# A change to a kernel

A Trainium2 kernel in raw Bass. Each change is traced through the code before it is run; then its result is given, and at the end why.

## The inputs

From the reference program:

~~~python
D_MODEL = 2048
BATCH = 1
SEQ = 256
DEPTH = 2
N_MIXERS = 2
HEAD_DIM = 128
MIX_WIDTH = D_MODEL
N_MEM_HEADS = 4
N_MIX_HEADS = (MIX_WIDTH - N_MEM_HEADS * HEAD_DIM) // HEAD_DIM
N_KV_GROUPS = 2
HEADS_PER_GROUP = N_MIX_HEADS // N_KV_GROUPS
N_MEM = 256
Q_BLOCK = 128
CMP_LEN = 32
CMP_STRIDE = 16
CMP_HIDDEN = 2 * HEAD_DIM
SEL_BLOCK = 64
N_SEL = 16
WINDOW = 512
N_BRANCH = 3
D_FF = 5632
CONV_WIDTH = 3
ROPE_THETA = 10000.0
NORM_EPS = 1e-6
SB_COLS = 3 * N_MIX_HEADS * HEAD_DIM + N_MEM_HEADS * HEAD_DIM
NSA_COLS = (N_MIX_HEADS * HEAD_DIM + 6 * N_KV_GROUPS * HEAD_DIM
            + N_BRANCH * N_MIX_HEADS + N_MEM_HEADS * HEAD_DIM)
kernel_name = "hybrid_stickbreak_nsa_memory_convffn"
_drawn_inputs = setup_inputs
def setup_inputs(seed: int = 0) -> dict:
    key = jax.random.key(seed)
    ks = jax.random.split(key, 16)
    f32 = jnp.float32
    n_sb = len(range(0, DEPTH, N_MIXERS))
    n_nsa = len(range(1, DEPTH, N_MIXERS))
    def normal(k, shape, scale):
        return jax.random.normal(k, shape, f32) * scale
    positions = (jax.random.randint(ks[2], (BATCH, 1), 0, 4096, dtype=jnp.int32)
                 + jnp.arange(SEQ, dtype=jnp.int32)[None, :])
    return {
        "x": normal(ks[0], (BATCH, SEQ, D_MODEL), 1.0),
        "mem": normal(ks[1], (BATCH, N_MEM, D_MODEL), 1.0),
        "positions": positions,
        "norm_g": 1.0 + normal(ks[3], (DEPTH, 5, D_MODEL), 0.05),
        "w_in_sb": normal(ks[4], (n_sb, D_MODEL, SB_COLS), D_MODEL ** -0.5),
        "w_in_nsa": normal(ks[5], (n_nsa, D_MODEL, NSA_COLS), D_MODEL ** -0.5),
        "cmp_pe": normal(ks[6], (n_nsa, 2, CMP_LEN, HEAD_DIM), 0.1),
        "cmp_w1": normal(ks[7], (n_nsa, 2, CMP_LEN * HEAD_DIM, CMP_HIDDEN), (CMP_LEN * HEAD_DIM) ** -0.5),
        "cmp_w2": normal(ks[8], (n_nsa, 2, CMP_HIDDEN, HEAD_DIM), CMP_HIDDEN ** -0.5),
        "w_mem_kv": normal(ks[9], (DEPTH, D_MODEL, 2 * N_MEM_HEADS * HEAD_DIM), D_MODEL ** -0.5),
        "w_o": normal(ks[10], (DEPTH, MIX_WIDTH, D_MODEL), MIX_WIDTH ** -0.5),
        "w_ffn_gate": normal(ks[11], (DEPTH, D_MODEL, D_FF), D_MODEL ** -0.5),
        "w_ffn_up": normal(ks[12], (DEPTH, D_MODEL, D_FF), D_MODEL ** -0.5),
        "ffn_conv_w": normal(ks[13], (DEPTH, CONV_WIDTH, D_FF), CONV_WIDTH ** -0.5),
        "ffn_conv_b": normal(ks[14], (DEPTH, D_FF), 0.01),
        "w_ffn_down": normal(ks[15], (DEPTH, D_FF, D_MODEL), D_FF ** -0.5),
    }
def setup_inputs(seed=0):
    import zlib
    import numpy as np
    out = dict(_drawn_inputs(seed))
    spreads = {}
    factors = {'ffn_conv_b': 7.036}
    for name, (base, spread) in spreads.items():
        noise = np.random.default_rng([zlib.crc32(name.encode()), seed]).standard_normal(out[name].shape)
        drawn = base * np.exp(spread * noise) if base else spread * noise
        out[name] = __import__('jax').numpy.asarray(drawn.astype(out[name].dtype))
    for name, factor in factors.items():
        out[name] = (out[name] * factor).astype(out[name].dtype)
    return out
~~~

## The kernel

This version passes the check below. Parts that the changes do not touch are left out, as marked.

~~~python
from contextlib import ExitStack, contextmanager
import numpy as np
import concourse.bass as bass
from concourse import mybir
F32 = mybir.dt.float32
F32R = mybir.dt.float32r
BF16 = mybir.dt.bfloat16
I32 = mybir.dt.int32
ACT = mybir.ActivationFunctionType
ALU = mybir.AluOpType
AX_X = mybir.AxisListType.X
P = 128
T = 256
D = 2048
DT = D // P
DFF = 5632
FT = DFF // P
HEADS, MEM_HEADS, GROUPS = 12, 4, 2
# ... lines 19 to 34 left out
C_FREQ, C_SIGN, C_EPS, C_HALFPI = (4 * P + k for k in range(4))
# ... lines 36 to 38 left out
class At:
    def __init__(self, base, step=0):
        self.base, self.step = base, step
    def __call__(self, i, k=0):
        return self.base + k if i is None or not self.step else i * self.step + (self.base + k)
    def slot(self, k=0):
        return (self.base + k) % RING
    def landings(self, i, k=0):
        first = 16 * ((self.base + k) // RING + 1)
        return first if i is None or not self.step else i * (16 * self.step // RING) + first
class Slot:
    def __init__(self, prev=None, w=None, chunk=None, pieces=None, operand=None, gate=None, order=None,
                 before=(), after=(), react=(), hooks=None, pair=None):
        self.w, self.chunk, self.pieces = w, chunk, pieces
        self.c = self.n = None
        self.operand = operand
        self.prev = prev
        self.gate = gate
# ... lines 57 to 62 stand in the diff
    plan = []
    state = {"c": 0, "n": 0}
    def add(rounds, slots):
        chunks, pieces = len(slots), sum(len(s.pieces) for s in slots)
        if rounds:
            assert chunks % 2 == 0 and pieces % RING == 0
        for s in slots:
            s.c = At(state["c"], chunks if rounds else 0)
            s.n = At(state["n"], pieces if rounds else 0)
            state["c"] += 1
            state["n"] += len(s.pieces)
            s.ahead = range(LEAD if state["n"] > len(s.pieces) else 0, RING)
            s.rest = range(RING, len(s.pieces) + LEAD)
            if s.pair == "first":
# ... lines 77 to 82 stand in the diff
        plan.append((rounds, slots))
    for l in range(2):
        last = None if l == 0 else ("memv", (0, At(3)))
        k0 = Slot(w=f"mem{l}", chunk=At(0), pieces=K16, operand=f"amem{l}", prev=last)
        v0 = Slot(w=f"mem{l}", chunk=At(1), pieces=K16, operand=f"amem{l}", prev=("memk", (l, At(0))))
        if l == 0:
            k0.react, k0.gate = [("feed", 0)], ("h", 0, 0)
            v0.react = [("feed", 1)]
            k0.pair, v0.pair = "first", "second"
        else:
            k0.after, k0.react, k0.gate = [("vT", At(3))], [("feed", 2)], ("h", 1, None)
            v0.react = [("vcopy", (0, 3, At(3))), ("feed", 3)]
        add(None, [k0, v0])
        add(3, [
            Slot(w=f"mem{l}", chunk=At(2, 2), pieces=K16, operand=f"amem{l}", prev=("memv", (l, At(0, 1))),
                 after=[("vT", At(4 * l, 1))]),
            Slot(w=f"mem{l}", chunk=At(3, 2), pieces=K16, operand=f"amem{l}", prev=("memk", (l, At(1, 1))),
# ... lines 100 to 102 left out
    for g in range(MEM_HEADS):
        extra.setdefault(g + 1, ([], []))[0].append(("memA", g))
        extra.setdefault(g + 2, ([], []))[0].append(("memB", g))
        extra.setdefault(g + 2, ([], []))[1].append(("memA", g))
        extra.setdefault(g + 3, ([], []))[0].append(("memC", g))
        extra.setdefault(g + 3, ([], []))[1].append(("memB", g))
        extra.setdefault(g + 4, ([], []))[1].append(("memC", g))
    rank = {"memC": 0, "memB": 1, "memA": 2}
# ... lines 111 to 113 left out
        after, react = extra.get(k, ([], []))
        return ordered(after), ordered(react)[::-1]
    slots = []
    for g in range(MEM_HEADS):
        after, react = memory_steps(g)
        slots.append(Slot(w="in0", chunk=At(g), pieces=K16, operand="h", after=after, react=react,
                          prev=("memv", (1, At(3))) if g == 0 else ("qm", g - 1)))
    slots[0].after = [("vT", At(7))] + slots[0].after
    slots[0].gate, slots[0].react = ("h", 2, 1), [("feed", 4)]
    slots[1].react = [("vcopy", (1, 3, At(7)))] + slots[1].react
# ... lines 124 to 130 left out
        s.after = s.after + [("stick" + "ABC"[j], (At(0), 0))]
# ... lines 132 to 134 left out
    slots = []
    for h in range(2):
        p, q = h % 2, (h + 1) % 2
        before, this = (At(2 + h - 1, 2), q), None
# ... lines 139 to 144 left out
        s.w, s.chunk, s.pieces, s.operand = "in0", At(10 + j, 6), K16, "h"
# ... lines 146 to 149 left out
        first.gate = ("o", l)
# ... lines 151 to 153 left out
        add(7, [Slot(w=f"out{l}", chunk=At(2 + k, 2), pieces=K16, operand="o", prev=("y", (l, 1, At(1 + k, 2))))
                for k in range(2)])
    def ffn(l):
# ... lines 157 to 165 left out
        add(None, [
            Slot(w=f"down{l}", chunk=At(0), pieces=K44, operand="mid", prev=("up", (l, At(FT - 1))),
                 gate=("mid", l)),
# ... lines 169 to 180 left out
        Slot(prev=("qkv", ("v", 1)), react=[("stickC", (At(10), 0)), ("stickA", h11), ("stickB", h11), ("stickC", h11)],
             hooks={8: [("stickA", h11)], 10: [("stickB", h11)], 11: [("stickC", h11)]}),
        Slot(prev=("y", (0, 1, At(0)))))
# ... lines 184 to 189 left out
    slots = []
# ... lines 191 to 197 left out
        s.after, s.react = [], []
        slots.append(s)
    slots[0].before, slots[0].gate = [("post", 1)], ("h", 4, 3)
    slots[0].react = [("post", 1), ("feed", 6)]
    slots[0].pair, slots[1].pair = "first", "second"
# ... lines 203 to 221 left out
    for s in slots:
        mem = [x for x in s.after if x[0] in rank]
        s.after = [x for x in s.after if x[0] not in rank] + ordered(mem)
        mem = [x for x in s.react if x[0] in rank]
        s.react = [x for x in s.react if x[0] not in rank] + ordered(mem)[::-1]
# ... lines 227 to 237 left out
        Slot(prev=kinds[-1], before=[("nsaC", 9), ("nsaB", 10)],
             react=[("nsaA", 10), ("nsaB", 9), ("nsaE", 10), ("nsaC", 8), ("nsaS", 10), ("nsaB", 10), ("nsaC", 9),
                    ("nsaA", 11), ("nsaE", 11), ("nsaC", 10), ("nsaS", 11), ("nsaB", 11), ("nsaC", 11)],
             hooks={8: [("nsaC", 10), ("nsaA", 11)], 10: [("nsaB", 11), ("nsaC", 11)]}),
        Slot(prev=("y", (1, 1, At(0)))))
# ... lines 243 to 250 left out
    def done(self, ins, meanwhile=None):
        ins.then_inc(self.sem, 1)
        self.n += 1
        if meanwhile:
            meanwhile()
        self.eng.wait_ge(self.sem, self.value())
# ... lines 257 to 262 left out
class Filler:
# ... lines 264 to 268 left out
    def all(self):
        while self.left:
            self()
# ... lines 272 to 275 left out
def ends_product(s):
    return bool(s.before) and s.before[0][0] == "post"
def tiles_in(s, j):
    return s.pieces[j] if j < len(s.pieces) else PIECE
def source(s, i, j):
# ... lines 281 to 284 left out
def build(nc, A):
    with ExitStack() as ctx:
# ... lines 287 to 306 left out
        root = sb("root", [P, T])
        rpost = sb("rpost", [P, T])
        rx = sb("rx", [P, T])
        vtmp, rmem = acc, sq1
        with ExitStack() as over:
            sq = sb("sq", [P, 4, T], F32, over)
        with ExitStack() as over:
            gp = sb("gp", [P, T + 8], F32, over)
# ... lines 315 to 328 left out
        (_, _, _, _, qm_0, pm_0, ptm_0, q2, k2, vT2, vtok, ab, ex, ln, rl, sp, aw) = region([
            ("o_b", [P, DT, 2, T], F32R), ("memT_b", [P, DT, T], F32), ("km0_b", [P, MEM_HEADS, T], F32),
            ("vm0_b", [P, 2, MEM_HEADS, P], F32), ("qm_0", [P, MEM_HEADS, T], F32), ("pm_0", [P, 2, T], F32),
            ("ptm_0", [P, 2, T], F32), ("q2", [P, 2, T], F32), ("k2", [P, 2, T], F32), ("vT2", [P, 2, T], F32),
            ("vtok", [P, 2, P], F32), ("ab", [P, 384], F32), ("ex", [P, 384], F32), ("ln", [P, 384], F32),
            ("rl", [P, 384], F32), ("sp", [P, 384], F32), ("aw", [P, 384], F32)])
# ... lines 335 to 354 left out
        guard = sb("guard", [P, 8])
# ... lines 356 to 364 left out
        SA, SB, TA, TB, OB, XB = (bank(n) for n in ("SA", "SB", "TA", "TB", "OB", "XB"))
        landed = [sem(f"landed{k}") for k in range(RING)]
        hi_done, lo_done, piece_done = sem("hi_done"), sem("lo_done"), sem("piece_done")
        cross_done, evac_done = sem("cross_done"), sem("evac_done")
        s_gains = sem("s_gains")
        s_memq = [sem(f"s_mem{k}") for k in range(4)]
        s_x, s_small = sem("s_x"), sem("s_small")
        s_l1, s_spill = sem("s_l1"), sem("s_spill")
        s_out = sem("s_out")
        dve_step, act_step, pool_step = sem("dve_step"), sem("act_step"), sem("pool_step")
        sq_ready, sq_read = sem("sq_ready"), sem("sq_read")
        post_stat, root_ready, xn_ready = sem("post_stat"), sem("root_ready"), sem("xn_ready")
        hh_ready, h_done = sem("hh_ready"), sem("h_done")
        rpost_ready, rx_ready, yn_ready = sem("rpost_ready"), sem("rx_ready"), sem("yn_ready")
# ... lines 379 to 397 left out
        def col(c):
            return cst[:, c:c + 1]
# ... lines 400 to 403 left out
        SMALL = 16 * 3
        ROOT_S, ROOT_P = (1, 2, 4, 6, 8), (3, 5, 7, 9)
        FEEDS = [
# ... lines 407 to 412 left out
        STATS = [sum(bool(f[5]) for f in FEEDS[:k]) for k in range(len(FEEDS))]
# ... lines 414 to 419 left out
        for rounds, slots in PLAN:
# ... lines 421 to 427 left out
        def _(sp):
            def load(s, i, j):
                k = s.n.slot(j)
                if s.n.base + j >= RING:
                    sp.wait_ge(lo_done, s.n(i, j - RING + 1))
                c, off, kt = source(s, i, j)
                w = A[s.w]
                src = (w[c] if isinstance(c, int) else w[bass.ds(c, 1)].rearrange("o p k n -> (o p) k n"))
                src = src[:, off:off + kt, :].rearrange("p k n -> p (k n)")
                sp.dma_start(raw[k][:, 0:kt * P], src).then_inc(landed[k], 16)
            def layer1_loads():
                sp.wait_ge(piece_done, L0_DOWN_END)
                sp.wait_ge(s_spill, 32)
                sp.dma_start(km1b[:], A["spill_k"]).then_inc(s_l1, 16)
                sp.dma_start(vm1b[:], A["spill_v"]).then_inc(s_l1, 16)
                sp.dma_start(w2[:], A["cmp_w2"]).then_inc(s_l1, 16)
                sp.dma_start(pe[:], A["cmp_pe"]).then_inc(s_l1, 16)
                sp.dma_start(ra[:].bitcast(I32), A["positions"]).then_inc(s_l1, 16)
            def memory_quarter(q):
                sp.dma_start(memT[:, 4 * q:4 * q + 4, :], A["memT"][:, 4 * q:4 * q + 4, :]).then_inc(s_memq[q], 16)
            for rounds, slots in PLAN:
                def body(i):
                    for s in slots:
                        for j in range(len(s.pieces)):
                            load(s, i, j)
                            if s.n.base + j == 0:
                                memory_quarter(0)
# ... lines 455 to 464 stand in the diff
                else:
                    body(None)
            for j in range(DT // 2):
                sp.wait_ge(xn_ready, (3 * DT) // 2 + j + 1)
                sp.dma_start(A["out"][:, 2 * j:2 * j + 2, :], x[:, 2 * j:2 * j + 2, :]).then_inc(s_out, 16)
            sp.wait_ge(s_out, 16 * DT // 2)
        @block.tensor
        def _(pe_):
# ... lines 473 to 475 left out
            def stats(k, c):
                if (k, c) == (0, 0):
                    pe_.wait_ge(s_small, SMALL)
                pe_.wait_ge(sq_ready, DT * k + c + 1)
                mm(SB[:, T:2 * T], ones, sq[:, c % 4, :], start=c == 0, stop=c == DT - 1,
                   skip_group_check=True).then_inc(sq_read, 1)
            def post(k):
                pe_.wait_ge(acc_done, (DT - 1) * (k + 1))
                mm(SB[:, 0:T], ones, acc[:], start=True, stop=False, skip_group_check=True)
                pe_.wait_ge(yt_read, DT * (k + 1))
                mm(SB[:, 0:T], ones, sq1[:], start=False, stop=True, skip_group_check=True).then_inc(post_stat, 1)
            def transposes_of_v(s, i, u, src):
                pe_.wait_ge(evac_done, s.c(i))
                if u.base >= 1:
                    pe_.wait_ge(x_read, u(i))
                tr(XB[:, 0:P], src[:, 0:P], ident)
                tr(XB[:, P:2 * P], src[:, P:2 * P], ident).then_inc(x_written, 1)
            def stickA(s, i, a):
# ... lines 494 to 499 left out
            def stickB(s, i, a):
# ... lines 501 to 504 left out
                add(SA[:, T:T + P], neg_l, sp[:, T:T + P], False).then_inc(c_ready, 1)
            def stickC(s, i, a):
# ... lines 507 to 509 left out
                pe_.wait_ge(o_done, hd(i, 0 if hd.base == 0 else MEM_HEADS)) if hd.base else None
                add(OB[:, 0:T], vtok[:, 0, :], aw[:, 0:T], True, False)
                add(OB[:, P:T], vtok[:, 1, :], aw[:, T:T + P], False).then_inc(pv_ready, 1)
            def memA(s, i, g):
                l, k = divmod(g, MEM_HEADS)
                pe_.wait_ge(evac_done, s.c(i))
# ... lines 516 to 520 left out
            def memB(s, i, g):
# ... lines 522 to 534 left out
            def gatesT(s, i, u):
                pe_.wait_ge(evac_done, s.c(i))
# ... lines 537 to 594 left out
            def gemm(s, i):
                if s.c.base >= 2:
                    pe_.wait_ge(evac_done, s.c(i, -1))
# ... lines 598 to 605 left out
                if s.gate and s.gate[0] == "mid":
                    pe_.wait_ge(mid_done, FT * s.gate[1] + FT - 1)
                for j, kts in enumerate(s.pieces):
                    pe_.wait_ge(lo_done, s.n(i, j + 1))
                    for _ in range(kts):
# ... lines 611 to 613 left out
                        if s.gate:
                            if s.gate[0] == "h":
                                pe_.wait_ge(h_done, DT * s.gate[1] + kt + 1)
                            elif s.gate[0] == "o" and kt < HEADS:
                                pe_.wait_ge(o_done, 16 * s.gate[1] + MEM_HEADS + kt + 1)
                            elif s.gate[0] == "mid" and kt == FT - 1:
                                pe_.wait_ge(mid_done, FT * (s.gate[1] + 1))
# ... lines 621 to 633 left out
            def gemm_pair(s, i, s2):
                act = dest[s.operand]
                piece, k = 0, 0
                for half, kts in enumerate(s.pieces):
                    for kt in range(k, k + kts):
                        for b, chunk in enumerate((s, s2)):
                            if kt == k:
                                pe_.wait_ge(lo_done, s.n(i, piece + b + 1))
                            if kt == 0 and chunk.c.base >= 2:
                                pe_.wait_ge(evac_done, chunk.c(i, -1))
                            if b == 0:
                                pe_.wait_ge(h_done, DT * s.gate[1] + kt + 1)
# ... lines 646 to 655 left out
            for rounds, slots in PLAN:
                def body(i):
                    for s in slots:
                        for step, a in s.before:
                            steps[step](s, i, a)
                        if s.pair:
                            if s.pair == "first":
                                gemm_pair(s, i, slots[slots.index(s) + 1])
                        else:
                            gemm(s, i)
                        for step, a in s.after:
                            steps[step](s, i, a)
# ... lines 668 to 672 left out
            post(3)
        @block.scalar
        def _(act_):
            act = nc.scalar.activation
            me = Steps(act_, act_step)
            act_.dma_start(gains[:], A["gains"]).then_inc(s_gains, 16)
            act_.wait_ge(s_gains, 16)
            def round_piece(s, i, j):
                k, kt = s.n.slot(j), tiles_in(s, j)
                act_.wait_ge(landed[k], s.n.landings(i, j))
                if s.n.base + j >= RING:
                    act_.wait_ge(piece_done, s.n(i, j - RING + 1))
                act(hi[k][:, 0:kt * P], raw[k][:, 0:kt * P], ACT.Copy).then_inc(hi_done, 1)
# ... lines 686 to 691 stand in the diff
            def square_root(src):
                act(root[:], src, ACT.Sqrt, bias=col(C_EPS), scale=1.0 / D).then_inc(root_ready, 1)
            def feed(f, fill):
                src, l, gain, dst, tiles, squares, after = FEEDS[f]
                t = memT if src == "mem" else x
                tiles, squares = list(tiles), list(squares)
                def arrived(c):
# ... lines 699 to 705 stand in the diff
                    if n < len(tiles):
                        c = tiles[n]
                        arrived(c)
                        act(dest[dst][:, c, 0, :], t[:, c, :], ACT.Copy, scale=gains[:, l, gain, c:c + 1])\
                            .then_inc(hh_ready, 1)
                    if n < len(squares):
                        c = squares[n]
                        seen = DT * STATS[f] + c
                        arrived(c)
                        if seen >= 4:
                            act_.wait_ge(sq_read, seen - 3)
                        act(sq[:, c % 4, :], t[:, c, :], ACT.Square).then_inc(sq_ready, 1)
                    if n % 4 == 3:
# ... lines 719 to 734 stand in the diff
                hd, p = a
                act_.wait_ge(z_ready, hd(i, 1))
                me.done(act(ab[:], SA[:, 0:384], ACT.Abs, scale=SCALE))
                nc.scalar.sem_inc(abs_ready, 1)
                me.done(act(ex[:], ab[:], ACT.Exp, scale=-1.0))
                act(ln[:], ex[:], ACT.Ln, bias=1.0).then_inc(ln_ready, 1)
            def stickB(i, a):
                hd, p = a
                act_.wait_ge(c_ready, hd(i, 1))
                act(aw[:], SA[:, 0:384], ACT.Exp, scale=SCALE).then_inc(a_ready, 1)
            def memA(i, g):
                act_.wait_ge(mb_ready, g + 1)
                for t in range(2):
                    m = act(pms[g // MEM_HEADS][:, t, :], SB[:, t * T:(t + 1) * T], ACT.Exp, bias=nb[:, t:t + 1],
                            scale=SCALE, accum_out=sums[:, t:t + 1])
                    m.then_inc(me_ready, 1)
            def memB(i, g):
                act_.wait_ge(mt_ready, g + 1)
                act(ptms[g // MEM_HEADS][:].rearrange("p a t -> p (a t)"), TA[:, :], ACT.Copy).then_inc(mpt_ready, 1)
            def trig():
                act_.wait_ge(red_ready, 1)
                act(sinT[:], rb[:], ACT.Sin).then_inc(trig_ready, 1)
                me.done(act(us[:], rb[:], ACT.Abs))
                act(cosT[:], us[:], ACT.Sin, scale=-1.0, bias=col(C_HALFPI)).then_inc(trig_ready, 1)
            def blocks(a):
                k, n = a
                act_.wait_ge(blkf_ready, n)
                act(blk[k][:, :, 0, :], (blkf0, blkf1)[k][:], ACT.Copy).then_inc(blkh_ready, 1)
            def hidden(k):
                act_.wait_ge(hid_ready, k + 1)
                act(ehid[:, 0, :], hid[:, k % 2, :], ACT.Exp, scale=-1.0).then_inc(hexp_ready, 1)
            def gates():
                act_.wait_ge(x_written, 25)
                act(eg[:], XB[:, 0:T].rearrange("p (t c) -> p t c", t=2)[:, :, 0:36], ACT.Exp, scale=-1.0)\
                    .then_inc(gexp_ready, 1)
            def nsaE(i, hd):
                act_.wait_ge(nb_ready, hd + 1)
                spans = [(ps_c[:, 0, 0:NC], SA[:, 384:384 + NC]), (ps_c[:, 1, 0:NC], SA[:, 400:400 + NC]),
                         (ps_s[:, 0:P], SA[:, 0:P]), (ps_s[:, P:384], SA[:, P:384]),
                         (ps_w[:, 0:P], SB[:, 0:P]), (ps_w[:, P:384], SB[:, P:384])]
                for k, (dst, src) in enumerate(spans):
                    act(dst, src, ACT.Exp, bias=nb[:, k:k + 1], scale=SCALE, accum_out=sums[:, k:k + 1])\
                        .then_inc(ne_ready, 1)
            def nsaB(i, hd):
                act_.wait_ge(nt_ready, hd + 1)
                act(pt_s[:], TA[:, 0:384], ACT.Copy).then_inc(npt_act, 1)
            def silu(l, f, i):
# ... lines 782 to 788 stand in the diff
                def body(i):
                    for s in slots:
                        fill = Filler(round_piece, s, i)
                        feeds = any(step == "feed" for step, _ in s.react)
                        if s.prev:
                            take_cross(s, i)
                            if ends_product(s):
# ... lines 796 to 803 stand in the diff
                        if not feeds:
                            fill.all()
# ... lines 806 to 816 stand in the diff
                        body(i)
                else:
                    body(None)
            take_cross(None, None)
            last_square(3)
            post(3)
        @block.vector
        def _(dve):
            tt, ts, stt = nc.vector.tensor_tensor, nc.vector.tensor_scalar, nc.vector.scalar_tensor_tensor
            me = Steps(dve, dve_step)
            dve.wait_ge(s_gains, 16)
            def split_piece(s, i, j):
                k, kt = s.n.slot(j), tiles_in(s, j)
                dve.wait_ge(hi_done, s.n(i, j + 1))
                tt(lo[k][:, 0:kt * P], raw[k][:, 0:kt * P], hi[k][:, 0:kt * P].bitcast(F32), ALU.subtract)\
                    .then_inc(lo_done, 1)
            def split_out(dst, k, src):
                def part(n):
                    return dst[:, k, n, :] if isinstance(k, int) else \
                        dst[:, bass.ds(k, 1), n, :].rearrange("p o t -> p (o t)")
                me.done(ts(part(0), src, 1.0, None, ALU.mult))
                return tt(part(1), src, part(0).bitcast(F32), ALU.subtract)
            def take(s, i, fill):
                kind, a = s.prev if s is not None else ("y", (1, 3, At(DT - 1)))
                c = s.c(i) if s is not None else CHUNKS
# ... lines 842 to 850 stand in the diff
                    scaled(vtmp[:], rmem)
                elif kind == "qm":
                    scaled(qms[0 if s.w == "in0" else 1][:, a, :], rx)
                elif kind == "qkv":
                    scaled({"q": q2, "k": k2, "v": vT2}[a[0]][:, a[1], :], rx)
                elif kind == "v":
                    j = GROUPS * a[0] + a[1]
                    if j:
                        dve.wait_ge(x_written, 20 + j)
                    scaled(vtmp1[:], rx)
                elif kind == "vc":
                    scaled(vc[:, a, :], rx)
                elif kind == "gates":
                    scaled(gt[:], rx)
                elif kind == "rope":
# ... lines 866 to 869 left out
                    tt(ub[:], main, cr, ALU.add).then_inc(rope_in, 1)
                    half = P // 2
                    tt(us[0:half], gb[b][half:P, 0:T], cross[half:P, b, :], ALU.add).then_inc(rope_in, 1)
                    tt(us[half:P], gb[b][0:half, 0:T], cross[0:half, b, :], ALU.add).then_inc(evac_done, 1)
                elif kind == "hid":
                    me.done(tt(hid[:, a % 2, :], gb[b][:, 0:2 * NC], cross[:, b, 0:2 * NC], ALU.add), fill)
                    nc.vector.sem_inc(evac_done, 1)
                    nc.vector.sem_inc(hid_ready, 1)
                    fill.all()
                    dve.wait_ge(hexp_ready, a + 1)
                    me.done(ts(ehid[:, 1, :], ehid[:, 0, :], 1.0, None, ALU.add))
                    me.done(nc.vector.reciprocal(ehid[:, 2, :], ehid[:, 1, :]))
                    tt(hs[:, a // 2, a % 2, :], hid[:, a % 2, :], ehid[:, 2, :], ALU.mult).then_inc(hs_ready, 1)
                elif kind == "y":
# ... lines 884 to 886 left out
                    p = c.base % 2
                    if n + c.base >= 1:
                        dve.wait_ge(yt_read, cc + n)
                    me.done(tt(yt[:, p, :], main, cr, ALU.add))
                    nc.vector.sem_inc(evac_done, 1)
                    nc.vector.sem_inc(yt_ready, 1)
                    me.done(ts(one(y, cc), yt[:, p, :], gains[:, l, gain, bass.ds(cc, 1)], None, ALU.mult))
                elif kind == "gate":
# ... lines 895 to 903 stand in the diff
                    me.done(ts(cv[:, 0, :], gp[:, 0:T], tap(0), tap(3), ALU.mult, ALU.add))
                    me.done(stt(cv[:, 1, :], gp[:, 1:T + 1], tap(1), cv[:, 0, :], ALU.mult, ALU.add))
                    stt(cv[:, 2, :], gp[:, 2:T + 2], tap(2), cv[:, 1, :], ALU.mult, ALU.add).then_inc(conv_ready, 1)
                elif kind == "up":
                    l, f = a[0], a[1](i)
                    me.done(tt(up[:], main, cr, ALU.add), fill)
                    nc.vector.sem_inc(evac_done, 1)
                    fill.all()
                    dve.wait_ge(sgr_ready, f + (FT * l + 1))
                    me.done(tt(up[:], up[:], sgr[:], ALU.mult))
                    split_out(mid, f, up[:]).then_inc(mid_done, 1)
            rope_seen = [0]
            def feed(f, fill):
                src, l, gain, dst, tiles, squares, after = FEEDS[f]
                t, d = (memT if src == "mem" else x), dest[dst]
                def low(n):
                    c = tiles[n]
                    dve.wait_ge(hh_ready, FED[f] + n + 1)
                    stt(d[:, c, 1, :], t[:, c, :], gains[:, l, gain, c:c + 1], d[:, c, 0, :].bitcast(F32),
                        ALU.mult, ALU.subtract).then_inc(h_done, 1)
                for n in range(0, len(tiles), 2):
                    if after is not None:
                        add_pair(after, n // 2)
                    if n >= 2 or after is None:
                        m = n - 2 if after is not None else n
                        low(m)
                        low(m + 1)
                    if n % 4 == 2:
                        fill()
                if after is not None:
                    low(len(tiles) - 2)
# ... lines 935 to 943 stand in the diff
            def post(k):
                dve.wait_ge(root_ready, ROOT_P[k])
                me.done(nc.vector.reciprocal(rpost[:], root[:]))
                nc.vector.sem_inc(rpost_ready, 1)
                for j in range(lead(k)):
                    m = tt(pair(y, j), pair(y, j), r_pair, ALU.mult)
                me.done(m)
            def add_pair(k, j):
                if j >= lead(k):
                    dve.wait_ge(yn_ready, (DT // 2 - lead(0)) * k + j - lead(k) + 1)
                tt(pair(x, j), pair(x, j), pair(y, j), ALU.add).then_inc(xn_ready, 1)
            def vcopy(i, a):
# ... lines 956 to 958 left out
                dst = vm[l][:, :, k, :] if isinstance(k, int) else \
                    vm[l][:, :, bass.ds(k, 1), :].rearrange("p s o d -> p s (o d)")
                ts(dst, XB[:, 0:T].rearrange("p (s d) -> p s d", s=2), 1.0, None, ALU.mult).then_inc(x_read, 1)
# ... lines 962 to 966 left out
            def stickA(i, a):
# ... lines 968 to 970 left out
                nc.vector.sem_inc(x_read, 1)
                nc.vector.sem_inc(vtok_ready, 1)
# ... lines 973 to 975 left out
                stt(sp[:], ln[:], 1.0 / SCALE, rl[:], ALU.mult, ALU.add).then_inc(sp_ready, 1)
# ... lines 977 to 980 left out
            def memA(i, g):
# ... lines 982 to 984 left out
                ts(nb[:, 0:2], mxs[:, 0:2], -SCALE, None, ALU.mult).then_inc(mb_ready, 1)
# ... lines 986 to 990 left out
                nc.vector.sem_inc(mp_ready, 1)
# ... lines 992 to 994 left out
            def blocks(a):
# ... lines 996 to 998 left out
                tt(blk[k][:, :, 1, :], bf[:], blk[k][:, :, 0, :].bitcast(F32), ALU.subtract).then_inc(blk_done, 1)
            def gates():
                dve.wait_ge(gexp_ready, 1)
                nc.vector.sem_inc(x_read, 1)
                me.done(ts(eg[:], eg[:], 1.0, None, ALU.add))
                me.done(nc.vector.reciprocal(G[:].rearrange("p h b t -> p t (h b)"), eg[:]))
            def kcmp_copy():
                dve.wait_ge(x_written, 26)
                me.done(nc.vector.tensor_copy(kcmp[:].rearrange("p g c -> p (g c)"), XB[:, 0:2 * NC]))
                nc.vector.sem_inc(x_read, 1)
                nc.vector.sem_inc(cmp_ready, 1)
            def vcmp_copy():
                dve.wait_ge(x_written, 27)
                me.done(nc.vector.tensor_copy(vcmp[0:NC].rearrange("p g d -> p (g d)"), XB[0:NC, 0:T]))
                nc.vector.sem_inc(x_read, 1)
                nc.vector.sem_inc(cmp_ready, 1)
            def nsaA(i, hd):
# ... lines 1016 to 1020 left out
                rm(mxs[:, 4:5], SB[:, 0:P], AX_X)
                me.done(rm(mxs[:, 5:6], SB[:, P:384], AX_X))
                ts(nb[:, 0:6], mxs[:, 0:6], GUARD, -SCALE, ALU.max, ALU.mult).then_inc(nb_ready, 1)
            def nsaS(i, hd):
                dve.wait_ge(ne_ready, 6 * hd + 6)
                me.done(ts(guard[:, 0:6], sums[:, 0:6], 1e-30, None, ALU.max))
                me.done(nc.vector.reciprocal(rs[:, 0:6], guard[:, 0:6]))
                me.done(tt(wgt[:, 0:6], rs[:, 0:6], G[:, hd, :, :].rearrange("p b t -> p (b t)"), ALU.mult))
                parts = [ps_c[:, 0, 0:NC], ps_c[:, 1, 0:NC], ps_s[:, 0:P], ps_s[:, P:384], ps_w[:, 0:P], ps_w[:, P:384]]
                for k, part in enumerate(parts):
                    m = ts(part, part, wgt[:, k:k + 1], None, ALU.mult)
# ... lines 1032 to 1039 left out
            steps = {
                "post": lambda i, a: post(a), "vcopy": vcopy, "vcopy1": vcopy1, "stickA": stickA, "stickC": stickC,
                "memA": memA, "memC": memC, "blocks": lambda i, a: blocks(a),
                "gates": lambda i, a: gates(), "kcmp": lambda i, a: kcmp_copy(), "vcmp": lambda i, a: vcmp_copy(),
                "nsaA": nsaA, "nsaS": nsaS, "nsaB": nsaB, "nsaC": nsaC}
            PER_TAKE = {"y": 2, "gate": 4, "up": 3, "memk": 1, "memv": 1, "qkv": 1}
            PER_STEP = {"stickA": 2, "stickC": 1}
            for rounds, slots in PLAN:
                def body(i):
                    for s in slots:
                        fill = Filler(split_piece, s, i)
                        feeds = any(step == "feed" for step, _ in s.react)
                        if s.prev:
                            if s.prev[0] == "gate" and i is None:
                                me.done(nc.vector.memset(gp[:, 0:2], 0.0))
                            take(s, i, (lambda: None) if feeds else fill)
                            if ends_product(s):
                                fill()
                        else:
                            fill()
                            fill()
                        if not feeds:
                            fill.all()
# ... lines 1063 to 1068 stand in the diff
                if rounds:
                    per = sum(PER_TAKE.get(s.prev[0], 0) + sum(PER_STEP.get(step, 0) for step, _ in s.react)
                              for s in slots)
                    with dve.Fori(0, rounds) as i, me.rounds(rounds, i, per):
                        body(i)
                else:
                    body(None)
            take(None, None, None)
            post(3)
# ... lines 1078 to 1080 left out
        def _(pool):
            tt = nc.gpsimd.tensor_tensor
            me = Steps(pool, pool_step)
            pool.dma_start(cst[:], A["consts"]).then_inc(s_small, 16)
            pool.dma_start(msk[:], A["masks"]).then_inc(s_small, 16)
            pool.dma_start(conv[:], A["conv"]).then_inc(s_small, 16)
            def squares(n, i, c):
                p = c.base % 2
                pool.wait_ge(yt_ready, c(i, n + 1))
                if c.base == 0:
                    me.done(tt(acc[:], yt[:, p, :], yt[:, p, :], ALU.mult))
                    nc.gpsimd.sem_inc(yt_read, 1)
                else:
                    me.done(tt(sq1[:], yt[:, p, :], yt[:, p, :], ALU.mult))
                    nc.gpsimd.sem_inc(yt_read, 1)
                    me.done(tt(acc[:], acc[:], sq1[:], ALU.add))
                nc.gpsimd.sem_inc(acc_done, 1)
# ... lines 1098 to 1103 left out
            def silu_over_rms(l, f):
                pool.wait_ge(silu_ready, f + (FT * l + 1))
                tt(sgr[:], sg[:], rx[:], ALU.mult).then_inc(sgr_ready, 1)
            def angles():
                ts = nc.gpsimd.tensor_scalar
                pool.wait_ge(s_l1, 16 * 5)
                pool.wait_ge(s_small, SMALL)
# ... lines 1111 to 1120 left out
                nc.gpsimd.sem_inc(red_ready, 1)
            def tables():
                pool.wait_ge(trig_ready, 2)
                pool.wait_ge(rx_ready, 4)
# ... lines 1125 to 1127 left out
            def windows(k):
# ... lines 1129 to 1139 left out
                nc.gpsimd.sem_inc(blkf_ready, 1)
            def rotate(k, dst):
# ... lines 1142 to 1144 left out
                tt(dst, ra[:], rb[:], ALU.add).then_inc(rope_done, 1)
            ropes = 0
            for rounds, slots in PLAN:
                if slots[0].w == "in0" and not rounds:
                    pool.wait_ge(evac_done, 16)
                    pool.wait_ge(x_read, 8)
                    pool.dma_start(A["spill_k"], km1[:]).then_inc(s_spill, 16)
                    pool.dma_start(A["spill_v"], vm1[:]).then_inc(s_spill, 16)
# ... lines 1153 to 1157 left out
                def body(i):
                    nonlocal ropes
                    for s in todo:
# ... lines 1161 to 1165 left out
                        elif s.prev[0] == "rope":
                            pool.wait_ge(evac_done, s.c(i))
                            rotate(ropes, ROPE_DEST[s.prev[1]])
                            ropes += 1
                        for step, a in s.react:
# ... lines 1171 to 1176 left out
                            elif step == "windows":
                                if a == 1:
                                    pool.wait_ge(evac_done, s.c(i))
# ... lines 1180 to 1187 left out
def kernel(x, mem, positions, norm_g, w_in_sb, w_in_nsa, cmp_pe, cmp_w1, cmp_w2, w_mem_kv, w_o,
# ... lines 1189 to 1246 left out
    A = {n: nc.dram_tensor("in_" + n, a.shape, mybir.dt.from_np(a.dtype), kind="ExternalInput").ap()
         for n, a in arrays.items()}
    A["spill_k"] = nc.dram_tensor("spill_k", (P, MEM_HEADS, T), F32, kind="Internal").ap()
    A["spill_v"] = nc.dram_tensor("spill_v", (P, 2, MEM_HEADS, P), F32, kind="Internal").ap()
    A["out"] = nc.dram_tensor("out", (P, DT, T), F32, kind="ExternalOutput").ap()
# ... lines 1252 to 1254 left out
~~~

## The check

Each version is built for the chip and then run in the instruction-level simulator with its race detector on. The run must end, and the outputs must be finite and agree with the reference within bounds. A version can fail by a data race, a semaphore race, a deadlock, NaN or inf, wrong values, a read of memory that it has not written, or a refusal by the build. The simulator fills memory that was never written with NaN and refuses most reads of bytes that still belong to an earlier tile. The race detector takes semaphore waits and drains, with what follows from them, as order. Queue order serves between TensorE's matmuls and transposes, except in the row-tile case below; on another engine it does not order a compute instruction's write after an earlier compute instruction's read, whatever the distance. It also counts as data races, when nothing orders them, two engines on one PSUM bank and 32-partition quadrant, reads included; two matmuls from different row tiles of one tiling mode into one bank and quadrant; and two Pool instructions in which different Q7 cores both read or both write the same 16 partitions, the cores being counted from each operand's start partition. A wait on an engine's compute instruction covers its earlier compute instructions. Most reads of SBUF or PSUM bytes last written under another tensor's name are refused, padding included.

## Change 1, to the kernel above

~~~diff
--- before.py
+++ after.py
@@ -57,6 +57,7 @@
         self.order = order
         self.before, self.after, self.react = before, after, react
         self.hooks = hooks or {}
+        self.source = None
         self.pair = pair
         self.ahead = self.rest = None
 def schedule():
@@ -77,6 +78,7 @@
                 s.rest = range(RING, 2 * len(s.pieces) + LEAD)
             elif s.pair == "second":
                 s.ahead = s.rest = ()
+                s.source = [a for step, a in slots[slots.index(s) - 1].react if step == "feed"][0]
         if rounds:
             state["c"] += chunks * (rounds - 1)
             state["n"] += pieces * (rounds - 1)
@@ -455,10 +457,8 @@
                             elif s.n.base + j == 1:
                                 for q in range(1, 4):
                                     memory_quarter(q)
-                        if s.w == "in1" and s.chunk(i) == 0:
+                        if s.w == "in1" and s.chunk(i) == 1:
                             layer1_loads()
-                        if s.c.base == 1:
-                            sp.dma_start(x[:], A["xT"]).then_inc(s_x, 16)
                 if rounds:
                     with sp.Fori(0, rounds) as i:
                         body(i)
@@ -686,6 +686,8 @@
             def take_cross(s, i, last_piece=None):
                 n = PIECES_ALL if s is None else s.n(i, 1 if s.pair == "second" else 0)
                 act_.wait_ge(piece_done, n)
+                if s is not None and s.c.base >= 3:
+                    act_.wait_ge(evac_done, s.c(i, -1))
                 b = (s.c.base - 1) % 2 if s is not None else (CHUNKS - 1) % 2
                 c = 2 * NC if s is not None and s.prev[0] == "hid" else T
                 act(cross[:, b, 0:c], gb[b][:, c:2 * c], ACT.Copy).then_inc(cross_done, 1)
@@ -699,7 +701,7 @@
                     if src == "mem":
                         act_.wait_ge(s_memq[c // 4], 16)
                     elif after is None:
-                        act_.wait_ge(s_x, 16)
+                        act_.wait_ge(s_x, 16 * 4)
                     else:
                         act_.wait_ge(xn_ready, (DT * after + c) // 2 + 1)
                 for n in range(max(len(tiles), len(squares))):
@@ -719,16 +721,20 @@
                         fill()
                 if squares:
                     fill.rest()
-                    if STATS[f] == 0:
-                        act_.wait_ge(s_small, SMALL)
-                    act_.wait_ge(sq_read, DT * (STATS[f] + 1))
-                    square_root(SB[:, T:2 * T])
+            def root_of_source(f):
+                if STATS[f] == 0:
+                    act_.wait_ge(s_small, SMALL)
+                act_.wait_ge(sq_read, DT * (STATS[f] + 1))
+                square_root(SB[:, T:2 * T])
+            def load_x(q):
+                part = slice(0, 4) if q is None else bass.ds(q * 4 + 4, 4)
+                act_.dma_start(x[:, part, :], A["xT"][:, part, :]).then_inc(s_x, 16)
             def last_square(k):
                 act_.wait_ge(yt_ready, DT * (k + 1))
                 act_.wait_ge(acc_done, (DT - 1) * (k + 1))
                 act(sq1[:], yt[:, (DT - 1) % 2, :], ACT.Square).then_inc(yt_read, 1)
+                act(guard[:, 7:8], col(C_EPS), ACT.Sqrt)
             def post(k):
-                act(guard[:, 7:8], col(C_EPS), ACT.Sqrt)
                 act_.wait_ge(post_stat, k + 1)
                 square_root(SB[:, 0:T])
             def stickA(i, a):
@@ -782,7 +788,7 @@
                 act_.wait_ge(conv_ready, FT * l + 1 + f if isinstance(f, int) else f + (FT * l + 1))
                 act(sg[:], cv[:, 2, :], ACT.Silu).then_inc(silu_ready, 1)
             steps = {
-                "post": lambda i, a: post(a), "stickA": stickA, "stickB": stickB, "memA": memA, "memB": memB,
+                "stickA": stickA, "stickB": stickB, "memA": memA, "memB": memB,
                 "trig": lambda i, a: trig(), "blocks": lambda i, a: blocks(a), "gates": lambda i, a: gates(),
                 "nsaE": nsaE, "nsaB": nsaB}
             for rounds, slots in PLAN:
@@ -796,8 +802,8 @@
                                 last_square(s.before[0][1])
                             if s.prev[0] == "up":
                                 silu(s.prev[1][0], s.prev[1][1](i), i)
-                            if ends_product(s):
-                                fill.all()
+                            if s.pair == "second":
+                                root_of_source(s.source)
                         if not s.prev:
                             fill()
                             fill()
@@ -806,11 +812,21 @@
                         if s.prev and s.prev[0] == "hid":
                             hidden(s.prev[1])
                         for step, a in s.react:
-                            if step == "feed":
+                            if step == "post":
+                                fill()
+                                post(a)
+                                fill()
+                            elif step == "feed":
                                 feed(a, fill)
+                                if FEEDS[a][5] and not s.pair:
+                                    root_of_source(a)
                             elif step in steps:
                                 steps[step](i, a)
                         fill.rest()
+                        if s.c.base == 1:
+                            load_x(None)
+                        elif s.c.base == 2:
+                            load_x(i)
                 if rounds:
                     per = 2 * sum(step == "stickA" for s in slots for step, _ in s.react)
                     with act_.Fori(0, rounds) as i, me.rounds(rounds, i, per):
@@ -842,9 +858,17 @@
                 b = ((s.c.base if s is not None else CHUNKS) - 1) % 2
                 dve.wait_ge(cross_done, c)
                 main, cr = gb[b][:, 0:T], cross[:, b, :]
+                def bank_free():
+                    nc.vector.sem_inc(evac_done, 1)
+                    rms_of_source(s.source)
+                second = s is not None and s.pair == "second"
                 def scaled(dst, r):
-                    me.done(tt(cr, main, cr, ALU.add), fill)
-                    tt(dst, cr, r[:], ALU.mult).then_inc(evac_done, 1)
+                    me.done(tt(cr, main, cr, ALU.add), None if second else fill)
+                    if second:
+                        bank_free()
+                    m = tt(dst, cr, r[:], ALU.mult)
+                    if not second:
+                        m.then_inc(evac_done, 1)
                 if kind == "memk":
                     scaled(one(km[a[0]], a[1](i)), rmem)
                 elif kind == "memv":
@@ -895,9 +919,14 @@
                     l, f = a[0], a[1](i)
                     if l == 0 and a[1].base == 0 and not a[1].step:
                         dve.wait_ge(s_spill, 32)
-                    me.done(tt(cr, main, cr, ALU.add), fill)
-                    me.done(tt(gp[:, 2:T + 2], cr, rx[:], ALU.mult), fill)
-                    nc.vector.sem_inc(evac_done, 1)
+                    if second:
+                        me.done(tt(cr, main, cr, ALU.add))
+                        bank_free()
+                        me.done(tt(gp[:, 2:T + 2], cr, rx[:], ALU.mult))
+                    else:
+                        me.done(tt(cr, main, cr, ALU.add), fill)
+                        me.done(tt(gp[:, 2:T + 2], cr, rx[:], ALU.mult), fill)
+                        nc.vector.sem_inc(evac_done, 1)
                     def tap(k):
                         return conv[:, l, f, k:k + 1] if isinstance(f, int) else \
                             conv[:, l, bass.ds(f, 1), k:k + 1].rearrange("p o k -> p (o k)")
@@ -935,9 +964,10 @@
                     low(len(tiles) - 1)
                 if squares:
                     fill.rest()
-                    dve.wait_ge(root_ready, ROOT_S[STATS[f]])
-                    me.done(nc.vector.reciprocal((rmem if src == "mem" else rx)[:], root[:]))
-                    nc.vector.sem_inc(rx_ready, 1)
+            def rms_of_source(f):
+                dve.wait_ge(root_ready, ROOT_S[STATS[f]])
+                me.done(nc.vector.reciprocal((rmem if FEEDS[f][0] == "mem" else rx)[:], root[:]))
+                nc.vector.sem_inc(rx_ready, 1)
             def pair(t, j):
                 return t[:, 2 * j:2 * j + 2, :]
             r_pair = rpost[:].rearrange("p (o t) -> p o t", o=1).broadcast_to((P, 2, T))
@@ -1063,6 +1093,8 @@
                         for step, a in s.react:
                             if step == "feed":
                                 feed(a, fill)
+                                if FEEDS[a][5] and not s.pair:
+                                    rms_of_source(a)
                             elif step in steps:
                                 steps[step](i, a)
                         fill.rest()
~~~

### Trace

**Step 1, the hunks in order.**
- `Slot.source` is added, and the second slot of a pair gets the first slot's feed number.
- SP: `layer1_loads` moves from in1 chunk 0 to chunk 1; the single `x` DMA goes.
- ACT `take_cross`: a new wait on `evac_done` guards `cross`.
- ACT feed: the `s_x` wait becomes 64.
- ACT: the square root leaves `feed` and becomes `root_of_source`; `load_x` is new; the Sqrt warm-up into `guard[:, 7:8]` moves to `last_square`.
- ACT: "post" leaves `steps` and gets a branch with a `fill()` on each side; `fill.all()` before the reacts goes; `load_x` runs after slots with base 1 and 2.
- DVE: `bank_free` in `scaled` and in "gate" for second slots; the reciprocal becomes `rms_of_source`.

**Step 2, the x load.** Does every tile of `x` arrive before it is read? Chunk bases are unique, because `state["c"]` only grows. Base 1 is the straight slot v0 of layer 0, so `load_x(None)` writes tiles 0 to 3. Base 2 is the first slot of `add(3, ...)`, so `load_x(i)` runs for i = 0, 1, 2 and writes 4:8, 8:12 and 12:16. That makes four DMAs of 16, which is 64. The four may finish in any order, and the DMA page says that only the full count proves landing; the printed wait asks for the whole total, so no partial count is trusted. DVE reads `x` in `low` after `hh_ready`, which ACT raises after its `s_x` wait.

**Step 3, could ACT wait for its own later DMA?** Feed 1 runs in v0, ahead of `load_x(None)`. If it read `x`, ACT would stop for ever. The FEEDS table is left out. However, layer 1's gate `("h", 1, None)` counts `h_done` 17 to 32 for `amem1`, and feeds add to `h_done` in order, so feed 1 holds memory tiles, before any `x` tile. Feeds 2 to 4 come after all three rounds. The suspicion closes.

**Step 4, layer1_loads.** It is now issued after the second slot's pieces. Do those pieces need `s_l1`? `load` waits only for `lo_done`. The first slot's `rest`, `range(RING, 2 * len + LEAD)`, needs the next slot's first pieces, which SP issues after `layer1_loads`; that waits for `piece_done` at `L0_DOWN_END` and `s_spill` 32. Layer 0's down product is complete before in1's products, and "gate" in layer 0 already waited for the spill. No cycle forms. That a slot has chunk 1 of in1 rests on left-out lines.

**Step 5, the fills around post.** Two slots of K16 make a round of four pieces in `gemm_pair`'s halves, consistent with RING 4 and LEAD 2. Those values are not printed. `ahead` is then pieces 2 and 3. ACT now rounds piece 2 before `post(a)` and piece 3 after it, so all four are rounded before `feed` blocks on `sq_read >= seen - 3`. DVE splits one by `fill()` after the take and one by the feed's `n % 4 == 2`. PE's `post` comes in `before` and needs no piece of this pair. PE can therefore pass each kt and run each `stats`. The remaining pieces go in `fill.rest()`, after all squares have been issued.

**Step 6, root and reciprocal in the second slot.** ACT at v0: `take_cross` waits for `piece_done` at base + 3, the three pieces that end with the first chunk's last. Then `root_of_source(0)` waits for `sq_read` 16 and raises `root_ready` 1. DVE at v0: `cross_done`, the add, `evac_done`, then `root_ready >= ROOT_S[0] = 1`, the reciprocal into `rmem`, and the multiply. ACT needs nothing from DVE in between. The sequence of roots stays mem 1, x 2, post 3, ffn 4, post 5, in1 6, 7, 8, 9. A feed outside a pair that has squares calls both halves directly. `root` was last read by DVE's `post`, and ACT has since waited for `xn_ready`, which comes later on DVE.

**Step 7, cross read after evac_done.** In a second slot, `evac_done` rises and afterwards `tt(dst, cr, r[:])` still reads `cross`. Can ACT overwrite it? At c = 1 the buffer is b = 0; its next write is at c = 3, which now waits for `evac_done` 2. That increment belongs to a DVE instruction after the multiply, and a wait covers the engine's earlier ones. Base 2 has no wait: at i = 1, c = 4 writes b = 1, last read at c = 2, and ACT already waited for `evac_done` 2 at c = 3. At i = 2, c = 6 follows the wait for 4 at c = 5. The later pairs have bases above 3, so they are covered.

**Step 8, does the new wait lock up?** ACT at slot c needs DVE's take of slot c - 1. That take may call `fill`, which needs `hi_done` from ACT's `fill.all()` in the same slot c - 1, already issued. "up" raises `evac_done` before `sgr_ready`; "hid" before `hexp_ready`; "y" needs `yt_read` from Pool or from an earlier `last_square`. A second take raises it before `root_ready`. The printed kinds all let ACT go on.

**Step 9, who takes evac_done for a finished dst?** After change 1 a second slot's dst is written later than its increment. Layer 0's `km` slice is read many slots later. In the ffn pair, "gate" passes its result through `conv_ready`. In in1 the kind of chunk 0 is left out. A "qm" there with `memA` in slot 1's `after` would race on `qms`, and its PE write of `SB` would meet ACT's root read. A "rope" there would never call `rms_of_source`. A "vc" would be safe if the windows step comes a slot later, since that later `evac_done` covers the write. The printed lines name none, so no fault is shown.

**Step 10, SB and guard.** After the memory and ffn pairs, PE next writes `SB` for squares or for a product's end, which depend on later ACT work than the root. `guard[:, 7:8]` is apart from `guard[:, 0:6]`, and `C_EPS` landed with `s_small`. The "gate" count in loops stays 4, matching `PER_TAKE`.

**Step 11, weighing.** No printed line gives a certain fault. The riskiest access is the read of `cr` after `bank_free`; `act_.wait_ge(evac_done, s.c(i, -1))` closes it. The open doubt is the first in1 chunk, where a race would be met first. The forecast is a pass.

Verdict before the run: it passes the check (chance of passing: 76 in 100).

### Result

The version failed with a data race.

~~~text
RaceCondition: Single-core race (core 0)
WRITE(gp) without proper synchronization with prior op READ(sq) which is PE instruction #2583, but this WRITE is only synchronized with PE instructions through #2578.
Prior Instruction I-2473 :  PE Matmult wait:S[sq_ready]>=45 out=[dt.float32@SB_set+256:[[512, 128], [1, 256]]] in=[dt.float32@sq_set:[[1024, 128], [1, 256]], dt.float32@cst_set:[[516, 128], [1, 128]]] start_tensor_calc=False stop_tensor_calc=False tile_size=(128, 128) tile_position=(0, 0)  update:S[sq_read]++1
Current Instruction I-8489 : DVE Memset out=[dt.float32@gp_set:[[264, 128], [1, 2]]] mode=Const constant=0  update:S[dve_step]++1
~~~

## Trying a fix

PE's prior matmul reads `sq` in `stats(2, 12)`: 16 * 2 + 12 + 1 = 45, and tile 12 uses slot 12 % 4 = 0. That `READ(sq)` is PE #2583, while the DVE memset of `gp[:, 0:2]` is ordered only behind PE #2578. `sq` and `gp` are built in separate `over` blocks and likely share bytes. Formerly `feed` ended on `root_ready`, raised after ACT had waited for `sq_read` 48, so the memset in the next slot was ordered. The change moved that wait into `rms_of_source`, which `bank_free` calls inside `take`; the memset still stands before `take`. A repair must put the memset behind the root wait. Placed in "gate" after both branches, it follows the wait already there, paired or not. The other printed `gp` write and the `cv` writes already follow it.

~~~diff
--- before.py
+++ after.py
@@ -928,4 +928,6 @@
                         me.done(tt(gp[:, 2:T + 2], cr, rx[:], ALU.mult), fill)
                         nc.vector.sem_inc(evac_done, 1)
+                    if i is None:
+                        me.done(nc.vector.memset(gp[:, 0:2], 0.0))
                     def tap(k):
                         return conv[:, l, f, k:k + 1] if isinstance(f, int) else \
@@ -1081,6 +1083,4 @@
                         feeds = any(step == "feed" for step, _ in s.react)
                         if s.prev:
-                            if s.prev[0] == "gate" and i is None:
-                                me.done(nc.vector.memset(gp[:, 0:2], 0.0))
                             take(s, i, (lambda: None) if feeds else fill)
                             if ends_product(s):
~~~

The memset now follows `root_ready` 4, hence `sq_read` 48 and every `sq` read of that feed. It still completes before the first tap reads `gp`. It runs only where `i` is None, so the loop count of 4 for "gate" stays, and no wait or space is added. The remaining risk is a hidden second fault in the in1 pair, whose first kind is left out and whose early `evac_done` may release an unwritten destination. Chance of passing: 77 in 100.

The patched version passed the check.

The run confirms that the reported race is gone and that none other is found; the patched version was not run on a chip. The patch cures the fault: the zeros are still written before the first tap, now behind the `root_ready` wait. It gives up only the memset's place ahead of `take`. The try's "A repair must put the memset behind the root wait" was too strict: a wait of DVE for `sq_read` 48 ahead of the memset would give the same order. The doubt about the first in1 chunk was a guess at left-out lines.

## Why change 1 failed

The check decides the case: a write needs order after another engine's read of the same bytes. Before the change, the `root_ready` wait at the end of the first slot's `feed` gave the memset that order. The Trainium skill's architecture page calls unsynchronised concurrent access to the same memory a real hazard, so a chip could sum zeros in place of two columns of squares; that is not run.

The trace in hindsight. No step visited `me.done(nc.vector.memset(gp[:, 0:2], 0.0))`. Step 6 followed the moved `root_ready` wait only for `root`, `rmem` and the multiply, and Step 10 asked only about `SB`, `guard` and the "gate" count. The wait had also ordered DVE's memset after the reads of `sq`.

Two printed facts would have shown it. The two `with ExitStack() as over:` blocks place `gp` over `sq`. The body runs the memset under `if s.prev[0] == "gate" and i is None:` ahead of `take`, while the moved wait sits inside `take`, after `cross_done`. Looking for a wait on DVE that covers the last `stats` read of slot 0, c = 12, and finding none before the memset closes the case. Step 11's "No printed line gives a certain fault" was therefore false, and its open doubt about the first in1 chunk pointed away from the fault; the patched version passed with that chunk's lines unchanged.

Steps 2 and 7 hold.

To carry over. When a wait moves later, list every read and write on that engine between its old and new place. Check whether a write touches bytes whose readers or writers that wait covered, or a read touches bytes whose writers it covered, and count buffers of other names that share those bytes. Each such access needs another order, or must move behind the wait.
